# A change to a kernel

A Trainium2 kernel in raw Bass. Each change is traced through the code before it is run; then its result is given, and at the end why.

## The inputs

From the reference program:

~~~python
D_MODEL = 2048
BATCH = 1
SEQ = 256
DEPTH = 2
N_MEM = 256
EPS = 1e-6
N_EVEN = (DEPTH + 1) // 2
N_ODD = DEPTH // 2
SB_HEADS = 4
SB_HEAD_DIM = 256
SB_WIDTH = SB_HEADS * SB_HEAD_DIM
SB_BLOCK = 128
SB_MASK_VALUE = -1e4
POOL_WINDOWS = (2, 4, 8, 16)
POOL_GROUPS = len(POOL_WINDOWS)
POOL_WIDTH = D_MODEL - SB_WIDTH
POOL_GROUP_DIM = POOL_WIDTH // POOL_GROUPS
EVEN_IN = 3 * SB_WIDTH + POOL_WIDTH
GLA_HEADS = 4
GLA_KEY_DIM = D_MODEL // 2
GLA_VAL_DIM = D_MODEL
GLA_HK = GLA_KEY_DIM // GLA_HEADS
GLA_HV = GLA_VAL_DIM // GLA_HEADS
GLA_GATE_RANK = 16
GLA_GATE_NORMALIZER = 16.0
GLA_CHUNK = 64
ODD_IN = 2 * GLA_KEY_DIM + 2 * GLA_VAL_DIM + GLA_GATE_RANK
X_HEADS = 4
X_HEAD_DIM = D_MODEL // X_HEADS
D_FF = -(-8 * D_MODEL // (3 * 256)) * 256
kernel_name = "stickbreak_pool_gla_hybrid_trunk"
F32 = jnp.float32
_drawn_inputs = setup_inputs
def setup_inputs(seed: int = 0) -> dict:
    key = jax.random.key(seed)
    ks = jax.random.split(key, 20)
    def nrm(k, shape, fan_in):
        return jax.random.normal(k, shape, F32) * (fan_in ** -0.5)
    D = D_MODEL
    return {
        "x": jax.random.normal(ks[0], (BATCH, SEQ, D), F32),
        "mem": jax.random.normal(ks[1], (BATCH, N_MEM, D), F32),
        "norms": 1.0 + 0.1 * jax.random.normal(ks[2], (DEPTH, 6, D), F32),
        "mem_norm": 1.0 + 0.1 * jax.random.normal(ks[3], (D,), F32),
        "even_w_in": nrm(ks[4], (N_EVEN, D, EVEN_IN), D),
        "pool_w": nrm(ks[5], (N_EVEN, POOL_GROUPS, POOL_GROUP_DIM, POOL_GROUP_DIM), POOL_GROUP_DIM),
        "pool_scale": 1.0 + 0.1 * jax.random.normal(ks[6], (N_EVEN, POOL_WIDTH), F32),
        "even_w_out": nrm(ks[7], (N_EVEN, D, D), D),
        "odd_w_in": nrm(ks[8], (N_ODD, D, ODD_IN), D),
        "gla_gate_w": nrm(ks[9], (N_ODD, GLA_GATE_RANK, GLA_KEY_DIM), GLA_GATE_RANK),
        "gla_gate_b": 0.1 * jax.random.normal(ks[10], (N_ODD, GLA_KEY_DIM), F32),
        "gla_gnorm": 1.0 + 0.1 * jax.random.normal(ks[11], (N_ODD, GLA_HV), F32),
        "odd_w_out": nrm(ks[12], (N_ODD, GLA_VAL_DIM, D), GLA_VAL_DIM),
        "xattn_wq": nrm(ks[13], (DEPTH, D, D), D),
        "xattn_wk": nrm(ks[14], (DEPTH, D, D), D),
        "xattn_wv": nrm(ks[15], (DEPTH, D, D), D),
        "xattn_wo": nrm(ks[16], (DEPTH, D, D), D),
        "ffn_w_gate": nrm(ks[17], (DEPTH, D, D_FF), D),
        "ffn_w_up": nrm(ks[18], (DEPTH, D, D_FF), D),
        "ffn_w_down": nrm(ks[19], (DEPTH, D_FF, D), D_FF),
    }
def setup_inputs(seed=0):
    import zlib
    import numpy as np
    out = dict(_drawn_inputs(seed))
    spreads = {}
    factors = {}
    for name, (base, spread) in spreads.items():
        noise = np.random.default_rng([zlib.crc32(name.encode()), seed]).standard_normal(out[name].shape)
        drawn = base * np.exp(spread * noise) if base else spread * noise
        out[name] = __import__('jax').numpy.asarray(drawn.astype(out[name].dtype))
    for name, factor in factors.items():
        out[name] = (out[name] * factor).astype(out[name].dtype)
    return out
~~~

## The kernel

This version passes the check below. Parts that the changes do not touch are left out, as marked.

~~~python
from collections import namedtuple
from contextlib import ExitStack
import concourse.bass as bass
from concourse import mybir
F32 = mybir.dt.float32
F32R = mybir.dt.float32r
ALU = mybir.AluOpType
ACT = mybir.ActivationFunctionType
AX_X = mybir.AxisListType.X
P = 128
NB = 512
EPS = 1e-6
MASKED = -1e4
CHUNK = 2048
W_SLOTS = 4
HALF = CHUNK // 2
# ... lines 17 to 21 left out
def build(nc, x, mem, norms, mem_norm, even_w_in, pool_w, pool_scale, even_w_out, odd_w_in, gate_w,
          gate_b, gnorm, odd_w_out, wq, wk, wv, wo, w_gate, w_up, w_down, out):
    T, D = x.shape
    MT = T // P
    KT = D // P
# ... lines 27 to 34 left out
    XH, XD = 4, D // 4
    assert (T, D, MT, KT, LAYERS) == (256, 2048, 2, 16, 2) and FF % NB == 0
# ... lines 37 to 45 left out
    DOWN = DOWN_LOADS + 6
# ... lines 47 to 147 left out
    with ExitStack() as ctx:
# ... lines 149 to 166 left out
        xres = sb("xres", [MT, D])
# ... lines 168 to 173 left out
        pre_gain = place("pre_gain", [D], F32, stage_at)
        gain = place("gain", [D], F32, area + 48 * KB)
# ... lines 176 to 188 left out
        memx = place("memx", [MT, D], F32, area + 16 * KB)
        y = place("y", [MT, D], F32, area)
        xg = place("xg", [MT, D], F32, area + 16 * KB)
        hx = place("hx", [MT, D], F32, area + 32 * KB)
        kx = place("kx", [KT, T], F32, area + 16 * KB)
        vx = place("vx", [MT, D], F32, area + 32 * KB)
# ... lines 195 to 198 left out
        vu = place("vu", [MT, D], F32, area + 16 * KB)
# ... lines 200 to 204 left out
        gv = place("gv", [MT, D], F32, area + 16 * KB)
        gr = place("gr", [MT, D], F32, area + 32 * KB)
# ... lines 207 to 235 left out
        ssq_part = sb("ssq_part", [MT, 4])
        ssq = sb("ssq", [MT])
        var = sb("var", [MT])
        rstd = sb("rstd", [MT])
        part = sb("part", [MT])
# ... lines 241 to 256 left out
        ps = ctx.enter_context(nc.psum_tensor("ps", [P, 8, NB], F32))
        kv_dram = nc.dram_tensor("kv_scratch", (LAYERS, 2, P, KT * T), F32, kind="Internal").ap()
        x_dram = nc.dram_tensor("x_scratch", (P, MT * D), F32, kind="Internal").ap()
# ... lines 260 to 273 left out
        m0_done = sem("m0_done")
# ... lines 275 to 295 left out
        part_done = sem("part_done")
# ... lines 297 to 299 left out
        var_done = sem("var_done")
# ... lines 301 to 306 left out
        raw_scaled = sem("raw_scaled")
# ... lines 308 to 340 left out
        def stepper(eng, s):
            n = [0]
            def then(ins):
                n[0] += 1
                ins.then_inc(s, 1)
                eng.wait_ge(s, n[0])
            return then
# ... lines 348 to 361 left out
        out_parts = [(0, slice(0, 1024)), (0, slice(1024, D)),
                     (1, slice(0, 1024)), (1, slice(1024, 1536)), (1, slice(1536, D))]
        block = ctx.enter_context(nc.Block())
        @block.sync
        def _(sp):
# ... lines 367 to 428 left out
        def _(pool):
            then = stepper(pool, pool_step)
# ... lines 431 to 434 left out
            then(nc.gpsimd.memset(ident[:], 0.0))
# ... lines 436 to 442 left out
            then(nc.gpsimd.memset(scan_m[:], 1.0))
            then(nc.gpsimd.memset(scan_m[:, :, 0:1], 0.0))
            n_roots = [0]
            def roots(ms, dst=rstd):
                for m in ms:
                    n_roots[0] += 1
                    pool.wait_ge(var_done, n_roots[0])
                    nc.gpsimd.tensor_tensor(dst[:, m:m + 1], var[:, m:m + 1], half[:, 0:1], ALU.pow)\
# ... lines 451 to 454 left out
            def spill_x(xs):
                for m in range(MT):
                    pool.wait_ge(x_done, xs - 1 + m)
                    pool.dma_start(x_dram[:, m * D:(m + 1) * D], xres[:, m, :]).then_inc(x_kept, 16)
# ... lines 459 to 489 left out
            for part, n_q in ((slice(0, T), T), (slice(T, 384), P)):
                pool.wait_ge(z_done, SBH)
                nc.gpsimd.affine_select(out=zs[:, :, part], in_=zs[:, :, part], compare_op=ALU.is_gt,
# ... lines 493 to 498 left out
            for l in range(LAYERS):
# ... lines 500 to 505 left out
                else:
# ... lines 507 to 509 left out
                    for t, q0 in ((0, 0), (1, P)):
                        part = gla_sc[:, :, t, q0:T]
                        nc.gpsimd.affine_select(out=part, in_=part, compare_op=ALU.is_ge, fill=0.0, base=0,
# ... lines 513 to 558 left out
        def _(act):
            then = stepper(act, act_step)
# ... lines 561 to 570 left out
            def split_halves(st, s, halves=range(2)):
# ... lines 572 to 578 left out
                for h in halves:
                    if c == 0 and h:
                        landed(0)
                    part = slice(h * HALF, (h + 1) * HALF)
                    nc.scalar.activation(w_hi[:, c % W_SLOTS, part], src[:, part], ACT.Copy).then_inc(hi_done, 1)
# ... lines 584 to 657 left out
            def token_hi(name):
                s_sum, s_hi, _ = sums_of(name)
# ... lines 660 to 736 left out
            def square_banks(banks, m):
                for b, part in banks:
# ... lines 739 to 741 left out
                    nc.scalar.activation(bank, bank, ACT.Square, accum_out=ssq_part[:, m, part:part + 1])\
                        .then_inc(bank_free[b], 1)
            def square_parts(m, last, junk=y):
                for b, n, done in last:
                    act.wait_ge(*done)
                    nc.scalar.activation(junk[:, m, n * NB:(n + 1) * NB], ps[:, b, :], ACT.Square,
                                         accum_out=ssq_part[:, m, n:n + 1]).then_inc(part_done, 1)
            xs_squared = [0]
            def turn(st, last, nxt, summed=False):
                early = len(last[1]) > 1
                square_parts(0, last[0])
                if summed:
                    split_halves(st, 0)
                    square_parts(1, last[1][:1])
                else:
                    square_parts(1, last[1][:early])
# ... lines 758 to 761 left out
                square_parts(1, last[1][early:])
# ... lines 763 to 770 left out
            def output(name, st_next, nxt):
# ... lines 772 to 774 left out
                def take_right():
                    for m in range(MT):
# ... lines 777 to 782 left out
                        nc.scalar.activation(hx[:, m, cols], bank, ACT.Square, accum_out=ssq_part[:, m, 1:2])                            .then_inc(bank_free[2 + m], 1)
# ... lines 784 to 855 left out
            for l in range(LAYERS):
                if l == 0:
# ... lines 858 to 869 left out
                    def soft_plus():
                        act.wait_ge(z_masked, 2)
                        then(nc.scalar.activation(sp_t[:], zs[:], ACT.Abs))
                        then(nc.scalar.activation(sp_t[:], sp_t[:], ACT.Exp, scale=-1.0))
# ... lines 874 to 888 left out
                else:
# ... lines 890 to 902 left out
                    def gate_parts():
                        for t in range(8):
                            b, j = WORK + t // 2, t % 2
                            part = ps[:, b, j * T:(j + 1) * T]
                            act.wait_ge(work_full[b], plan["gla_g"]["rf"] + 1)
                            nc.scalar.activation(gb[:, t, :, :].rearrange("p c t -> p (c t)"), part, ACT.Abs,
                                                 bias=vec[:, 8 + t:9 + t]).then_inc(g_done, 1)
                            ins = nc.scalar.activation(gate_u[:, t, :], part, ACT.Relu, bias=vec[:, 16 + t:17 + t],
# ... lines 911 to 913 left out
                    def gate_logs():
                        act.wait_ge(g_done, 8)
                        then(nc.scalar.activation(gb[:], gb[:], ACT.Exp, scale=-1.0))
# ... lines 917 to 922 left out
                    def exp_chunks():
                        act.wait_ge(gate_done, 1)
                        then(nc.scalar.activation(qi[:], gla_e[:], ACT.Exp, scale=s16))
# ... lines 926 to 1057 left out
                def take_raw(q):
                    for m in range(MT):
# ... lines 1060 to 1065 left out
                        nc.scalar.activation(bank, bank, ACT.Square, accum_out=ssq_part[:, m, q:q + 1])\
# ... lines 1067 to 1110 left out
                last = last_quad(d1, DOWN)
                act.wait_ge(raw_scaled, MT * (l + 1))
                if l < LAYERS - 1:
                    late = turn(strip_of("gla_qk"), last, f"pre_mix{l + 1}", True)
                else:
                    for m in range(MT):
                        square_parts(m, last[m], hx)
        @block.vector
        def _(dve):
            then = stepper(dve, dve_step)
            def src_of(n):
                return wide[n % WIDE][:]
            def split(st, s, halves=None):
# ... lines 1124 to 1128 left out
                for h in halves:
                    part = slice(h * HALF, (h + 1) * HALF)
                    dve.wait_ge(hi_done, 2 * c + h + 1)
                    nc.vector.tensor_tensor(w_lo[:, at_slot, part], src[:, part],
                                            w_hi[:, at_slot, part].bitcast(F32), ALU.subtract)\
# ... lines 1134 to 1138 left out
            def add(out, a, b):
                nc.vector.tensor_tensor(out, a, b, ALU.add).then_inc(add_done, 1)
# ... lines 1141 to 1143 left out
            def lead(st, before_1=nothing, before_3=nothing, before_2=nothing, second=nothing):
# ... lines 1145 to 1159 left out
                add(w_sum[:, (c + 1) % W_SLOTS, :], b11, b12)
                loaded(st.n + B22)
                dve.wait_ge(add_done, 4 * g + 1)
                add(b12, b22, b12)
                dve.wait_ge(add_done, 4 * g + 2)
                add(b11, b12, b11)
# ... lines 1166 to 1179 left out
            def rest11(st, before_5=nothing, before_7=nothing, before_9=nothing):
# ... lines 1181 to 1183 left out
                add(b21, b11, b21)
# ... lines 1185 to 1193 left out
            def snaps_to_banks(st, q_sb, p5_sb):
                dve.wait_ge(snap, 5 * st.g + 5)
                nc.vector.tensor_tensor(ps[:, 3, :], ps[:, 3, :], p5_sb, ALU.add).then_inc(snaps_added, 1)
                dve.wait_ge(w_used, st.c + 6 + W_SLOTS)
                nc.vector.tensor_tensor(ps[:, 2, :], ps[:, 2, :], q_sb, ALU.add).then_inc(snaps_added, 1)
            def right_banks(st, dsts, scale=None):
                dve.wait_ge(snap, 5 * st.g + 5)
                for m in range(MT):
# ... lines 1202 to 1206 left out
                    ins = nc.vector.tensor_tensor(dsts[m], bank, dsts[m], ALU.add) if scale is None else \
                        nc.vector.scalar_tensor_tensor(out=dsts[m], in0=bank, scalar=scale[:, m:m + 1],
                                                       in1=dsts[m], op0=ALU.mult, op1=ALU.add)
                    ins.then_inc(bank_free[2 + m], 1)
            def token_adds(name):
                s_sum = sums_of(name)[0]
                def first():
# ... lines 1214 to 1217 left out
                    for t, (k, m) in enumerate(((0, 0), (4, 0), (4, 1), (0, 1))):
                        tiles = (slice(None), slice(k, k + 4), slice(m * P, (m + 1) * P))
                        ins = nc.vector.tensor_tensor(s_sum[:, t, :, :], act_hi[tiles].bitcast(F32),
                                                      act_lo[tiles].bitcast(F32), ALU.add)
                    then(ins)
                def second():
                    for t, a, b in ((2, 3, 2), (3, 3, 0), (0, 0, 2)):
                        then(nc.vector.tensor_tensor(s_sum[:, t, :, :], s_sum[:, a, :, :], s_sum[:, b, :, :],
# ... lines 1226 to 1234 left out
            n_roots = [0]
            def root(m):
                nc.vector.tensor_scalar(var[:, m:m + 1], ssq[:, m:m + 1], 1.0 / D, EPS, ALU.mult, ALU.add)\
                    .then_inc(var_done, 1)
                n_roots[0] += 1
            def root_ready():
                dve.wait_ge(rstd_done, n_roots[0])
# ... lines 1242 to 1304 left out
            def scaled_y(b, m, n):
                cols = slice(n * NB, (n + 1) * NB)
                return nc.vector.tensor_tensor(y[:, m, cols], ps[:, b, :], gain[:, cols], ALU.mult)
# ... lines 1308 to 1312 left out
            def both_gains():
                then(nc.vector.tensor_tensor(pre_gain[:], pre_gain[:], gain[:], ALU.mult))
            def h_update(m):
                nc.vector.scalar_tensor_tensor(out=hx[:, m, :], in0=hx[:, m, :], scalar=rstd[:, m:m + 1],
                                               in1=xg[:, m, :], op0=ALU.mult, op1=ALU.add).then_inc(h_done, 1)
            def x_update(m):
                nc.vector.scalar_tensor_tensor(out=xres[:, m, :], in0=y[:, m, :], scalar=rstd[:, m:m + 1],
                                               in1=xres[:, m, :], op0=ALU.mult, op1=ALU.add).then_inc(x_done, 1)
# ... lines 1321 to 1325 left out
            def known_parts(m, eps=EPS):
                then(nc.vector.tensor_reduce(ssq[:, m:m + 1], ssq_part[:, m, 0:3], AX_X, ALU.add))
                then(nc.vector.tensor_scalar(part[:, m:m + 1], ssq[:, m:m + 1], 1.0 / D, eps, ALU.mult, ALU.add))
            def fresh_tile(m):
                nc.vector.scalar_tensor_tensor(out=xres[:, m, 0:HALF], in0=y[:, m, 0:HALF], scalar=rstd[:, m:m + 1],
                                               in1=xres[:, m, 0:HALF], op0=ALU.mult, op1=ALU.add).then_inc(x_left, 1)
                nc.vector.scalar_tensor_tensor(out=xres[:, m, HALF:D], in0=y[:, m, HALF:D], scalar=rstd[:, m:m + 1],
                                               in1=xres[:, m, HALF:D], op0=ALU.mult, op1=ALU.add).then_inc(x_done, 1)
# ... lines 1334 to 1338 left out
                nc.vector.tensor_tensor(hx[:, m, HALF:D], xres[:, m, HALF:D], pre_gain[:, HALF:D], ALU.mult)\
                    .then_inc(h_done, 1)
            def turn(st, last, nxt, known=False, summed=False, x_ready=(), fresh=False, first_row_zero=False):
                def post_root(m):
                    if known:
                        nc.vector.tensor_scalar(var[:, m:m + 1], ssq_part[:, m, 3:4], 1.0 / D, part[:, m:m + 1],
                                                ALU.mult, ALU.add).then_inc(var_done, 1)
                        n_roots[0] += 1
                    else:
                        then(nc.vector.tensor_reduce(ssq[:, m:m + 1], ssq_part[:, m, :], AX_X, ALU.add))
                        root(m)
                def free_bank(m, k):
                    b, n, _ = last[m][k]
                    scaled_y(b, m, n).then_inc(bank_free[b], 1)
                def last_y(m):
                    b, n, _ = last[m][-1]
                    then(scaled_y(b, m, n))
                    dve.sem_inc(bank_free[b], 1)
                def first_bank(m):
                    squared()
                    b, n, _ = last[m][0]
# ... lines 1360 to 1367 left out
                early = len(last[1]) > 1
                for k, (b, n, _) in enumerate(last[0]):
                    if summed and k == 0:
                        first_bank(0)
                        continue
                    squared()
                    if k < len(last[0]) - 1:
# ... lines 1375 to 1383 left out
                else:
                    then(scaled_h(b, 0, n))
                    root_ready()
                    h_update(0)
                    free_bank(0, len(last[0]) - 1)
# ... lines 1389 to 1393 left out
                for _ in last[1][early:]:
# ... lines 1395 to 1404 left out
                for b, n, _ in last[1][early:]:
                    ins = scaled_h(b, 1, n)
                then(ins)
# ... lines 1408 to 1411 left out
                for k in range(early, len(last[1])):
# ... lines 1413 to 1421 left out
            def output(name, st_next, nxt, x_ready, x_again_ready=(), first_row_zero=False):
                strips = plan[name]["strips"]
                first, second = strips
                def scale(i, q):
                    def run():
                        for m in range(MT):
# ... lines 1428 to 1432 left out
                            scaled_y(2 * q + m, m, 2 * i + q).then_inc(y_scaled, 1)
# ... lines 1434 to 1456 left out
                then(x_gained(1))
# ... lines 1458 to 1460 left out
                def scale_right():
                    for m in range(MT):
                        dve.wait_ge(bank_free[2 + m], second.u + 1)
                        cols = slice(NB, 2 * NB)
                        then(nc.vector.tensor_tensor(hx[:, m, cols], y[:, m, cols], pre_gain[:, cols], ALU.mult))
# ... lines 1466 to 1534 left out
            for l in range(LAYERS):
                if l == 0:
# ... lines 1537 to 1539 left out
                    def band_less_one():
                        dve.wait_ge(consts_done, 8)
                        for k in range(MT):
                            part = band[:, :, k, k * P:(k + 1) * P]
                            nc.vector.tensor_tensor(part, part, ident[:].unsqueeze(1).broadcast_to([P, 4, P]),
                                                    ALU.subtract).then_inc(band_done, 1)
                    def soft_plus():
                        dve.wait_ge(l_done, 1)
                        nc.vector.scalar_tensor_tensor(out=sp_t[:], in0=zs[:], scalar=0.0, in1=sp_t[:],
                                                       op0=ALU.max, op1=ALU.add).then_inc(sp_done, 1)
# ... lines 1550 to 1566 left out
                else:
# ... lines 1568 to 1594 left out
                    def gate_sum():
                        dve.wait_ge(l_gate, 1)
                        then(nc.vector.tensor_tensor(gate_u[:], gate_u[:], gb[:].rearrange("p k c t -> p k (c t)"),
                                                     ALU.add))
                    def scans(ts):
                        dve.wait_ge(pool_step, 3)
                        for t in ts:
                            ins = nc.vector.tensor_tensor_scan(
                                gb[:, t, :, :].rearrange("p c t -> p (c t)"), scan_m[:].rearrange("p c t -> p (c t)"),
                                gate_u[:, t, :], 0.0, ALU.mult, ALU.add)
                        then(ins)
# ... lines 1606 to 1625 left out
                    def state_queries():
                        dve.wait_ge(e_done, 4)
                        then(nc.vector.scalar_tensor_tensor(out=qt, in0=flat(gla_e), scalar=GK ** -0.5, in1=qt,
                                                            op0=ALU.mult, op1=ALU.mult))
                    def decayed_queries():
                        then(nc.vector.tensor_tensor(dec3[:].unsqueeze(2), dec[:, :, 1:2], dec[:, :, 2:3],
# ... lines 1632 to 1656 left out
                    def head_roots():
                        for b in range(WORK, 8):
                            dve.wait_ge(bank_free[b], plan["gla_o"]["r"] + 3)
                        nc.vector.tensor_scalar(ovar[:], ossq[:], 1.0 / GV, EPS, ALU.mult, ALU.add)\
# ... lines 1661 to 1701 left out
                def largest(h):
                    dve.wait_ge(work_full[WORK + h], plan[f"x_s{l}"]["rf"] + 1)
                    then(nc.vector.tensor_reduce(xden[:, h, :], ps[:, WORK + h, :].rearrange("p (m t) -> p m t", t=T),
# ... lines 1705 to 1707 left out
                def shares(h):
                    dve.wait_ge(exp_done, (l * XH + h) * MT + 2)
                    then(nc.vector.reciprocal(xrec[:, h, :], xden[:, h, :]))
# ... lines 1711 to 1763 left out
                def mid_sums(which, k):
                    s_sum = sums_of(which)[0]
                    nc.vector.tensor_tensor(s_sum[:, 2, :, :], mid_tokens(k, 1), mid_tokens(k + 4, 1), ALU.subtract)
                    then(nc.vector.tensor_tensor(s_sum[:, 3, :, :], mid_tokens(k, 1), mid_tokens(k, 0), ALU.subtract))
                    then(nc.vector.tensor_tensor(s_sum[:, 0, :, :], mid_tokens(k, 0), s_sum[:, 2, :, :], ALU.subtract))
# ... lines 1769 to 1771 left out
                    slot = set_slot(i, s)
                    dve.wait_ge(mid_hi, set_count(l, i, s))
                    nc.vector.tensor_tensor(act_lo[:, slot:slot + 4, :], mid[:, 8 + 4 * s:12 + 4 * s, :],
                                            act_hi[:, slot:slot + 4, :].bitcast(F32), ALU.subtract).then_inc(mid_lo, 1)
                def scaled_raw(m):
                    for q in range(2):
                        dve.wait_ge(bank_free[2 * q + m], d1.u + 1)
                    nc.vector.tensor_tensor(y[:, m, 0:HALF], raw[:, m, :], gain[:, 0:HALF], ALU.mult)\
                        .then_inc(raw_scaled, 1)
                def merge_right(second, i):
                    use = plan[name]["r"] + i + 2
                    dve.wait_ge(snap, 5 * second.g + 5)
                    nc.vector.tensor_tensor(p5_sb[:], ps[:, 7, :], p5_sb[:], ALU.add).then_inc(bank_free[7], 1)
                    dve.wait_ge(w_used, second.c + 6 + W_SLOTS)
                    nc.vector.tensor_tensor(q_sb[:], ps[:, 6, :], q_sb[:], ALU.add).then_inc(bank_free[6], 1)
                    dve.wait_ge(bank_free[7], use)
                    nc.vector.tensor_tensor(ps[:, 3, :], ps[:, 3, :], p5_sb[:], ALU.add).then_inc(merged, 1)
                    dve.wait_ge(bank_free[6], use)
                    nc.vector.tensor_tensor(ps[:, 2, :], ps[:, 2, :], q_sb[:], ALU.add).then_inc(merged, 1)
                def merge_left(second, i):
                    dve.wait_ge(w_used, second.c + 8 + W_SLOTS)
                    for m in range(MT):
                        dve.wait_ge(bank_free[WORK + m], plan[name]["r"] + i + 2)
                        nc.vector.tensor_tensor(ps[:, m, :], ps[:, m, :], left_of(i, m), ALU.add).then_inc(merged, 1)
                def add_b21(st):
                    dve.wait_ge(add_done, 4 * st.g + 3)
                    add(src_of(st.n + B21), src_of(st.n + B11), src_of(st.n + B21))
                    for k, load in ((4, B12), (5, B22), (6, B21)):
                        lo(st.c + k, src_of(st.n + load))
                def rest_down(i):
                    st = (d0, d1)[i]
                    second = second_group(st)
                    low = lambda j: lo(st.c + j, src_of(st.n + down_load(j)))
                    add_b21(st)
                    low(7)
                    set_lo(i, 2)
                    snaps_to_banks(st, q_sb[:], p5_sb[:])
                    low(8)
                    if i == 0:
                        mid_sums(f"second{l}", 8)
                    low(9)
                    set_lo(i, 3)
                    low(10)
                    low(11)
                    set_lo(i, 4)
                    low(12)
                    def first_four():
                        set_lo(i, 0)
                        if i == 0:
                            token_lo(f"second{l}")
                    lead(second, before_2=first_four, before_3=lambda: set_lo(i, 1))
                    add_b21(second)
                    low(B_CHUNK + 7)
                    set_lo(i, 5)
                    merge_right(second, i)
                    low(B_CHUNK + 8)
                    merge_left(second, i)
                    for j in range(B_CHUNK + 9, DOWN):
                        low(j)
                        for s in range(6, SETS):
                            if j == (set_chunks(s)[0] if s < SETS - 1 else (DOWN - 2, DOWN - 3)[i]):
                                set_lo(i, s)
                        if i and j in (DOWN - 5, DOWN - 3):
                            if j == DOWN - 5:
                                gain_ready()
                            scaled_raw((j - DOWN + 5) // 2)
                dve.wait_ge(w_used, sums_used(f"gu{l}", STRIPS - 1))
                mid_sums(name, 0)
                dve.wait_ge(mid_hi, SET_ROUNDS * l + 1)
                nc.vector.tensor_tensor(act_lo[:, 0:8, :], mid[:, 0:8, :], act_hi[:, 0:8, :].bitcast(F32), ALU.subtract)\
                    .then_inc(mid_lo, 1)
                last_gu = STRIPS - 1
                lead(d0, before_3=lambda: gather(last_gu, True), before_2=lambda: token_lo(name),
                     second=lambda: right_banks(gu[last_gu], (q_sb[:], p5_sb[:])))
                rest_down(0)
                lead(d1)
                rest_down(1)
                x_ready = ((x_back, back_count(f"gu{l}")),)
                last = last_quad(d1, DOWN)
                if l < LAYERS - 1:
# ... lines 1852 to 1861 stand in the diff
                            nc.vector.tensor_scalar(var[:, m:m + 1], ssq_part[:, m, 3:4], 1.0 / D, part[:, m:m + 1],
                                                    ALU.mult, ALU.add).then_inc(var_done, 1)
                            n_roots[0] += 1
                    then(ins)
                    if m == 0:
                        for ready in x_ready:
                            dve.wait_ge(*ready)
                    root_ready()
                    for m_out, cols in out_parts:
                        if m_out == m:
                            nc.vector.scalar_tensor_tensor(out=xres[:, m, cols], in0=y[:, m, cols],
                                                           scalar=rstd[:, m:m + 1], in1=xres[:, m, cols],
                                                           op0=ALU.mult, op1=ALU.add).then_inc(x_final, 1)
        @block.tensor
        def _(pe):
            pe.sem_inc(w_used, W_SLOTS)
            for b in range(8):
                pe.sem_inc(bank_free[b], 1)
            def mm(dst, lhs, rhs, start=True, stop=True, loose=False):
                return nc.tensor.matmul(dst, lhs, rhs, start=start, stop=stop, skip_group_check=loose)
            def skip(b, pl, k=0):
                pe.wait_ge(bank_free[b], pl["r"] + k + 1)
                pe.sem_inc(bank_free[b], 1)
                pe.sem_inc(work_full[b], 1)
            def emptied(b, pl, k=0):
                pe.wait_ge(bank_free[b], pl["r"] + k + 1)
            HI_HI, LO_HI, HI_LO = (act_hi, w_hi), (act_lo, w_hi), (act_hi, w_lo)
            def part_of(kt, m, s, k, dst, parts):
                a, w = parts
                return mm(dst, a[:, kt, m * P:(m + 1) * P], w[:, s, k * NB:(k + 1) * NB],
                          kt == 0 and parts is HI_HI, True, True)
            def quad_by_tile(st, q, ready=None, transpose_m=None, at_end=None):
                c, use = st.c + 4 * q, st.u + 1
                for m in range(MT):
                    pe.wait_ge(bank_free[2 * q + m], use)
                    for s in range(4):
                        if m == 0 and s == 3 and transpose_m is not None:
                            transpose_m(1)
                        if m == 1 and s == 3 and at_end is not None:
                            at_end(0)
                        if ready is not None:
                            ready(s, m)
                        for parts in (HI_HI, LO_HI, HI_LO):
                            for k in range(4):
                                if m == 0 and k % 2 == 0 and parts is not LO_HI:
                                    pe.wait_ge(hi_done if parts is HI_HI else lo_done, 2 * (c + s) + k // 2 + 1)
                                last = part_of(4 * s + k, m, (c + s) % W_SLOTS, k, ps[:, 2 * q + m, :], parts)
                        if m == MT - 1:
                            last.then_inc(w_used, 1)
                        elif s == 3:
                            last.then_inc(m0_done, 1)
            def quad(st, q, after_first=None, ready=None):
                c, use = st.c + 4 * q, st.u + 1
                for m in range(MT):
                    pe.wait_ge(bank_free[2 * q + m], use)
                for s in range(4):
                    pe.wait_ge(hi_done, 2 * (c + s + 1))
                    if s == 1 and after_first is not None:
                        after_first()
                    if ready is not None:
                        ready(s)
                    for ms in ((0, 1),) if s < 3 else ((0,), (1,)):
                        for parts in (HI_HI, LO_HI, HI_LO):
                            if parts is HI_LO:
                                pe.wait_ge(lo_done, 2 * (c + s + 1))
                            for k in range(4):
                                for m in ms:
                                    last = part_of(4 * s + k, m, (c + s) % W_SLOTS, k, ps[:, 2 * q + m, :], parts)
                        if ms == (0,):
                            last.then_inc(m0_done, 1)
                    last.then_inc(w_used, 1)
            def product(c, lhs, bank, start=False, lhs_lo=None):
                for a, w in ((lhs[0], w_hi), (lhs[1], w_hi), (lhs[0], w_lo)):
                    pe.wait_ge(lo_done if w is w_lo else hi_done, 2 * (c + 1))
                    if a is lhs[1] and lhs_lo is not None:
                        pe.wait_ge(*lhs_lo)
                    for k in range(4):
                        cols = slice(k * NB, (k + 1) * NB)
                        ins = mm(ps[:, bank, :], a[:, k, :], w[:, c % W_SLOTS, cols], start, True, True)
                        start = False
                return ins
            def tokens(k, m):
                part = (slice(None), slice(k, k + 4), slice(m * P, (m + 1) * P))
                return act_hi[part], act_lo[part]
            def strip11(st, name, after_0=None, after_3=None, after_9=None, after_6=None, after_7=None, at_end=None):
                c = st.c
                seven(st, name, after_0, after_3)
# ... lines 1949 to 1981 left out
            def seven(st, name, after_0=None, after_3=None, lhs_lo=None, b=0, use=None, halves=(0, 4), ready_3=()):
                c, snaps = st.c, 5 * st.g
                _, s_hi, s_lo = sums_of(name)
# ... lines 1985 to 2078 left out
            def opening_mem(st):
# ... lines 2080 to 2082 left out
                for s in range(4):
                    for ms in ((0, 1),) if s < 3 else ((0,), (1,)):
                        for parts in (HI_HI, LO_HI, HI_LO):
                            for k in range(4):
# ... lines 2087 to 2094 left out
                                for m in ms:
                                    last = part_of(4 * s + k, m, (c + s) % W_SLOTS, k, ps[:, m, :], parts)
                            if s < 3 and parts is (HI_HI if s else LO_HI):
                                transposed_mem(s + 1)
                        if ms == (0,):
                            last.then_inc(m0_done, 1)
                    last.then_inc(w_used, 1)
            turned_by = {pre: next_norm(pre) for pre in TURNS}
            turned_by["pre_mix0"] = transposes("pre_mix0", h_done, 0, y)
            def warm(n):
                for _ in range(n):
# ... lines 2106 to 2123 left out
            for l in range(LAYERS):
# ... lines 2125 to 2326 left out
                for i, st in enumerate(plan[f"down{l}"]["strips"]):
# ... lines 2328 to 2361 left out
                    if i:
                        by_tile(st, DOWN, last_sets, added, next_norm("pre_mix1") if l < LAYERS - 1 else None)
                        continue
# ... lines 2365 to 2392 left out
~~~

## The check

Each version is built for the chip and then run in the instruction-level simulator with its race detector on. The run must end, and the outputs must be finite and agree with the reference within bounds. A version can fail by a data race, a semaphore race, a deadlock, NaN or inf, wrong values, a read of memory that it has not written, or a refusal by the build. The simulator fills memory that was never written with NaN and refuses most reads of bytes that still belong to an earlier tile.

## Change 1, to the kernel above

~~~diff
--- before.py
+++ after.py
@@ -1852,10 +1852,12 @@
                     gain_ready(1)
                     late = turn(strip_of("gla_qk"), last, f"pre_mix{l + 1}", True, True, x_ready, True)
                     continue
+                dve.wait_ge(raw_scaled, MT * (l + 1))
                 for m in range(MT):
-                    for b, n, _ in last[m]:
+                    for b, n, done in last[m]:
+                        dve.wait_ge(*done)
+                        ins = scaled_y(b, m, n)
                         squared()
-                        ins = scaled_y(b, m, n)
                         if n == 2:
                             known_parts(m)
                         else:
~~~

### Trace

1. The single hunk lies in the VectorE block, in the tail reached only for l = 1.
 - It adds `dve.wait_ge(raw_scaled, MT * (l + 1))`, a wait for the value 4.
 - It unpacks `done` and adds `dve.wait_ge(*done)` per bank.
 - It moves `ins = scaled_y(b, m, n)` in front of `squared()`. This touches `ps[:, b, :]`, `y[:, m, n*512:(n+1)*512]`, `gain`, `part_done` and `ssq_part`.

2. Can the `raw_scaled` wait be met? `scaled_raw(m)` increments it by 1, under `if i and j in (DOWN - 5, DOWN - 3)`. The index `(j - DOWN + 5) // 2` gives m = 0 and m = 1. That is two increments per layer, so 2 after l = 0 and 4 after l = 1. Both increments of l = 1 are issued in `rest_down(1)`, earlier on the same engine. ScalarE waits on the same value with `act.wait_ge(raw_scaled, MT * (l + 1))`. VectorE is the only printed producer and 4 is the final count, so the wait is unambiguous and cannot hang.

3. What did `squared()` order? Its body is left out. It takes no arguments and is called once per bank in `turn`, before `free_bank` and before `ssq_part` is reduced. On ScalarE, `square_parts` increments `part_done` once per bank. `known_parts(m)` follows `squared()` and reads `ssq_part`, so in passing code `squared()` is the only candidate for the link from the ScalarE Square to VectorE. In the old order the chain per bank was: PE write, `act.wait_ge(*done)`, ScalarE read of `ps[:, b, :]`, `part_done`, VectorE read of `ps[:, b, :]`.

4. Is the PE write still ordered before the VectorE read? `dve.wait_ge(*done)` uses the same tuple ScalarE waits on before its read of that bank. The signals in the printed quads sit on the last matmul (`last.then_inc(m0_done, 1)`, `last.then_inc(w_used, 1)`). The Trainium skill, page "TensorE: Matmul & The Clock Gate", states that matmuls complete in program order, so an increment on the last one covers the earlier ones. This read-after-write is closed by the new wait. The bodies of `last_quad` and `by_tile` are left out.

5. Do the two readers of one bank stay apart? For l = 1 ScalarE runs `square_parts(m, last[m], hx)`: `act.wait_ge(*done)`, then `activation(junk[...], ps[:, b, :], ACT.Square, ...)`. VectorE now runs `dve.wait_ge(*done)`, then `tensor_tensor(y[:, m, cols], ps[:, b, :], gain[:, cols], ALU.mult)`. The tests `n == 2` and the else branch on `ssq_part[:, m, 3:4]` give two banks per m, n = 2 and n = 3.
 - m = 0, n = 2: both engines have passed `raw_scaled >= 4`, both are released by the same `done`, and both read all 128 partitions and 512 columns of bank b. No wait stands between them, since `squared()` now comes after the read.
 - m = 0, n = 3: VectorE has waited for the Square of the n = 2 bank only. ScalarE goes straight on to the n = 3 bank, and VectorE reads it after `known_parts(0)`. The two reads are again unordered.
 - m = 1, n = 2 and n = 3: the same pattern, four unordered pairs in all.
 ScalarE never waits on a VectorE signal inside `square_parts`, so the reverse order does not exist either.

6. Do two reads matter? The Trainium skill, page "PSUM — Partial Sum Buffer", states that any two different engines on one bank and quadrant at once raise `PSUM_COLLISION`, a ScalarE read against a VectorE read included, and that colliding readers mostly get wrong data. The kernel is raw Bass, so only the written semaphores separate the engines. The pair of step 5 is a bank conflict, first at m = 0, n = 2.

7. SBUF accesses of the moved instruction. ScalarE's junk output in this branch is `hx` (area + 32 KB), while `scaled_y` writes `y` (area + 0, 16 KiB), so those two are disjoint. `scaled_raw` wrote `y[:, m, 0:HALF]`; the moved write covers columns 1024 to 2047, and the step 2 wait orders it after `scaled_raw`'s read of `raw`, wherever `raw` is placed. `gain` was readied by `gain_ready()` at j = DOWN - 5.

8. Remaining dependencies. `squared()` is still called once per bank and still precedes `known_parts(m)` and the read of `ssq_part[:, m, 3:4]`, so counts and sums are unchanged. `then(ins)` still attaches to the last `scaled_y` of each m, ahead of the `xres` update that reads `y`. The operands are unchanged: one PSUM input, one SBUF input, an SBUF output. No space grows.

9. Weighing. The new waits are satisfiable and cover the PE write, and SBUF ordering holds. What the move removes is the only separation of ScalarE and VectorE on the last four banks, and the missing order is there on every schedule. The reservation is that both accesses are reads, and the Trainium skill does not say how the race detector treats such a pair. The forecast is a PSUM bank conflict between the ScalarE Square and `scaled_y` in the last layer.

Verdict before the run: it fails with a data race (chance of passing: 27 in 100).

### Result

The version failed with a data race.

~~~text
PsumBankConflict: PSUM bank conflict (core 0): Activation READ(ps) and the earlier DVE READ(ps) both use PSUM bank 0, partitions 0-31, and nothing orders them: the earlier instruction is DVE instruction #1556 and engine Activation is only synchronized with DVE instructions through #1553.
Prior Instruction I-8332 : DVE TensorTensor wait:S[m0_done]>=111 out=[dt.float32@y_76_set+1024:[[4096, 128], [1, 512]]] in=[dt.float32@ps_set:[[4096, 128], [1, 512]], dt.float32@gain_62_set+1024:[[2048, 128], [1, 512]]] op=AluOpType.mult 
Current Instruction I-5033 : ACT Activation wait:S[m0_done]>=111 out=[dt.float32@hx_78_set+1024:[[4096, 128], [1, 512]], dt.float32@ssq_part_119_set+2:[[8, 128], [1, 1]]] in=[dt.float32@ps_set:[[4096, 128], [1, 512]], 0, 1, 0] func=ActivationFunctionType.Square  update:S[part_done]++1
~~~

## Trying a fix

Step 5 found it: ScalarE's Square (I-5033) and `scaled_y` (I-8332) read bank 0 at m = 0, n = 2, both released by `m0_done` >= 111. The moved `squared()` removed their order. Keeping the early multiply needs the reverse order: each Square waits for its `scaled_y`.

~~~diff
--- before.py
+++ after.py
@@ -1115,5 +1115,7 @@
                 else:
                     for m in range(MT):
-                        square_parts(m, last[m], hx)
+                        for k in range(len(last[m])):
+                            act.wait_ge(raw_scaled, MT * (l + 1) + m * len(last[0]) + k + 1)
+                            square_parts(m, last[m][k:k + 1], hx)
         @block.vector
         def _(dve):
@@ -1857,5 +1859,6 @@
                     for b, n, done in last[m]:
                         dve.wait_ge(*done)
-                        ins = scaled_y(b, m, n)
+                        then(scaled_y(b, m, n))
+                        dve.sem_inc(raw_scaled, 1)
                         squared()
                         if n == 2:
@@ -1865,5 +1868,4 @@
                                                     ALU.mult, ALU.add).then_inc(var_done, 1)
                             n_roots[0] += 1
-                    then(ins)
                     if m == 0:
                         for ready in x_ready:
~~~

`then` waits for each multiply to finish before `raw_scaled` rises, so its values 5 to 8 release the four Squares one at a time and every bank has one reader. VectorE signals before `squared()`, so no cycle arises. Its own wait for 4 orders the new increments after those ScalarE's older wait counts. The risks are an unseen order in the left-out `squared()` that the early `y` write needs, and two banks per m; both look small. Chance of passing: 86 in 100.

The patched version passed the check.

The run confirms that the reverse order, `scaled_y` before the Square, passes the check; the patched version was not run on a chip. The patch cures the fault and keeps the early multiply. It gives up the two engines' overlap on one bank, and `then` now also holds VectorE after the n = 2 multiply. "every bank has one reader" is false: each bank still has two, one after the other.

## Why change 1 failed

The deciding rule comes from the Trainium skill, page "PSUM — Partial Sum Buffer": two engines on one bank and quadrant at once collide, reads against reads included. Before the change `squared()` stood before `scaled_y`. Its body is left out; it likely waits on the `part_done` increment that the Square carries, which kept the VectorE read behind the ScalarE read.

By that page a chip would be harmed when the reads overlap: `PSUM_COLLISION`, status 1004, and mostly wrong data for colliding readers (not run).

The trace in hindsight. The forecast was right, and steps 5 and 6, which hold, decided it. Step 3 inferred the left-out body of `squared()`; the `part_done` update on the Square agrees with it but does not prove it. Steps 4 and 5 rested on the left-out `last_quad`, step 7 on the left-out `gain_ready`. The message settles step 9's doubt: the detector reports a read against a read on one bank. It also confirms a `done` on `m0_done`. No run showed the other three unordered pairs of step 5 on their own; the patched version orders all four.

To carry over. When a raw Bass change moves an engine's access to a PSUM bank ahead of a wait, list every access, read or write, that another engine makes to the same bank and quadrant. A wait on the matmul's semaphore orders each reader after the write, but not the two readers against each other.
